# A change to a kernel

A Trainium2 kernel in raw Bass. Each change is traced through the code before it is run; then its result is given, and at the end why.

## The inputs

From the reference program:

~~~python
D_MODEL = 2048
BATCH = 1
SEQ = 256
DEPTH = 1
DEC_BATCH = 8
DEC_SEQ = 4
PAST_LEN = 256
PAGE_SIZE = 128
HEAD_DIM = 128
N_HEADS_TOTAL = D_MODEL // HEAD_DIM
N_HEADS_B = N_HEADS_TOTAL // 2
N_GROUPS_A = N_HEADS_TOTAL - N_HEADS_B
W_B = N_HEADS_B * HEAD_DIM
W_A = N_GROUPS_A * HEAD_DIM
D_MIX = W_A + W_B
CHUNK = 128
MOBA_BLOCK = 256
MOBA_TOPK = 3
MOBA_GATHER_ROWS = 64
NUM_BUCKETS = 32
MAX_DISTANCE = 1024
CONV_W = 3
D_FF = ((8 * D_MODEL // 3 + 127) // 128) * 128
ALPHA = (2 * DEPTH) ** 0.25
BETA = (8 * DEPTH) ** -0.25
LN_EPS = 1e-5
NEG_INF = -1e30
kernel_name = 'hymba_gmlp_moba_convffn_decoder_step'
_drawn_inputs = setup_inputs
def setup_inputs(seed: int = 0) -> dict:
    key = jax.random.key(seed)
    ks = jax.random.split(key, 32)
    f32 = jnp.float32
    n_pages = PAST_LEN // PAGE_SIZE
    n_used = DEC_BATCH * n_pages
    n_phys = n_used + max(1, n_used // 4)
    def nrm(k, shape, s):
        return jax.random.normal(k, shape, f32) * s
    page_table = jax.random.permutation(ks[0], n_phys)[:n_used].reshape(DEC_BATCH, n_pages).astype(jnp.int32)
    return {
        'x_prompt': nrm(ks[1], (BATCH, SEQ, D_MODEL), 1.0),
        'x_sample': nrm(ks[2], (DEC_BATCH, DEC_SEQ, D_MODEL), 1.0),
        'cache_k': nrm(ks[3], (DEPTH, n_phys, PAGE_SIZE, N_HEADS_B, HEAD_DIM), 1.0),
        'cache_v': nrm(ks[4], (DEPTH, n_phys, PAGE_SIZE, N_HEADS_B, HEAD_DIM), 1.0),
        'state_ffn_conv': nrm(ks[5], (DEPTH, DEC_BATCH, CONV_W - 1, 2 * D_FF), 1.0),
        'page_table': page_table,
        'c_prompt': nrm(ks[6], (BATCH, D_MODEL), 1.0),
        'c_sample': nrm(ks[7], (DEC_BATCH, D_MODEL), 1.0),
        'w_ada': nrm(ks[8], (DEPTH, D_MODEL, 6 * D_MODEL), 0.5 * D_MODEL ** -0.5),
        'b_ada': nrm(ks[9], (DEPTH, 6 * D_MODEL), 0.02),
        'w_in': nrm(ks[10], (DEPTH, D_MODEL, 3 * W_B + 2 * W_A), D_MODEL ** -0.5),
        'ln_sgu_g': 1.0 + nrm(ks[11], (DEPTH, W_A), 0.1),
        'ln_sgu_b': nrm(ks[12], (DEPTH, W_A), 0.02),
        'w_s': nrm(ks[13], (DEPTH, N_GROUPS_A, CHUNK, CHUNK), CHUNK ** -0.5),
        'b_s': 1.0 + nrm(ks[14], (DEPTH, N_GROUPS_A, CHUNK), 0.1),
        'rel_bias': nrm(ks[15], (NUM_BUCKETS, N_HEADS_B), 0.5),
        'norm_a_g': 1.0 + nrm(ks[16], (DEPTH, W_A), 0.1),
        'norm_b_g': 1.0 + nrm(ks[17], (DEPTH, W_B), 0.1),
        'w_out': nrm(ks[18], (DEPTH, D_MIX, D_MODEL), BETA * D_MIX ** -0.5),
        'ln1_g': 1.0 + nrm(ks[19], (DEPTH, D_MODEL), 0.1),
        'ln1_b': nrm(ks[20], (DEPTH, D_MODEL), 0.02),
        'w_up': nrm(ks[21], (DEPTH, D_MODEL, 2 * D_FF), D_MODEL ** -0.5),
        'w_conv': nrm(ks[22], (DEPTH, CONV_W, 2 * D_FF), CONV_W ** -0.5),
        'b_conv': nrm(ks[23], (DEPTH, 2 * D_FF), 0.02),
        'w_down': nrm(ks[24], (DEPTH, D_FF, D_MODEL), BETA * D_FF ** -0.5),
        'ln2_g': 1.0 + nrm(ks[25], (DEPTH, D_MODEL), 0.1),
        'ln2_b': nrm(ks[26], (DEPTH, D_MODEL), 0.02),
    }
def setup_inputs(seed=0):
    import zlib
    import numpy as np
    out = dict(_drawn_inputs(seed))
    spreads = {}
    factors = {'ln_sgu_b': 2.905,
     'b_s': 6.115,
     'norm_a_g': 5.522,
     'norm_b_g': 5.584,
     'ln1_b': 2.878,
     'b_conv': 8.0,
     'ln2_b': 2.907}
    for name, (base, spread) in spreads.items():
        noise = np.random.default_rng([zlib.crc32(name.encode()), seed]).standard_normal(out[name].shape)
        drawn = base * np.exp(spread * noise) if base else spread * noise
        out[name] = __import__('jax').numpy.asarray(drawn.astype(out[name].dtype))
    for name, factor in factors.items():
        out[name] = (out[name] * factor).astype(out[name].dtype)
    return out
~~~

## The kernel

This version passes the check below. Parts that the changes do not touch are left out, as marked.

~~~python
import math
from contextlib import ExitStack
import concourse.bass as bass
import numpy as np
from concourse import mybir
F32 = mybir.dt.float32
F32R = mybir.dt.float32r
I32 = mybir.dt.int32
ALU = mybir.AluOpType
ACT = mybir.ActivationFunctionType
AX = mybir.AxisListType
P = 128
D = 2048
SEQ = 256
NSEQ, TOK = 8, 4
SAMP = NSEQ * TOK
ROWS = SEQ + SAMP
HEADS = 8
# ... lines 19 to 21 left out
KT = D // P
FT = FF // P
BUCKETS, MAXDIST = 32, 1024
# ... lines 25 to 29 left out
CW = UW - 2
# ... lines 31 to 101 left out
V_ADA, V_G1, V_B1, V_NA, V_NB, V_G2, V_B2, V_CONV = 0, 96, 112, 128, 136, 144, 160, 176
V_SG = V_CONV + 4 * 2 * FT
V_SB = V_SG + HEADS
V_ALL = V_SB + HEADS
# ... lines 106 to 109 left out
def buckets(n):
    nf = np.maximum(n, 1).astype(np.float32)
    half = BUCKETS // 2
# ... lines 113 to 131 left out
class Steps:
    def __init__(self, eng, sem):
        self.eng, self.sem, self.n, self.it, self.per, self.start = eng, sem, 0, None, 0, 0
    def link(self, ins):
        self.n += 1
        ins.then_inc(self.sem, 1)
        self.eng.wait_ge(self.sem, self.n if self.it is None else self.it * self.per + self.n)
# ... lines 139 to 144 left out
def decoder_layer_program(nc, io, n_phys):
    with ExitStack() as ctx:
        base = (nc.sbuf_base + 31) // 32 * 32
        ctx.enter_context(nc.sbuf_tensor("arena", [P, SBUF_BYTES // 4], F32))
        top = 0
        def place(name, shape, dt=F32, over=None):
            nonlocal top
            size = (4 * int(np.prod(shape[1:])) + 31) // 32 * 32
            offset = top if over is None else over
            if over is None:
                top += size
            assert offset + size <= SBUF_BYTES - 32, (name, offset + size)
            return nc.alloc_sbuf_tensor_at(name, shape, dt, offset=base + offset), offset
        T = KT * ROWS
        xT, _ = place("xT", [P, T])
        hH, o_h = place("hH", [P, T], F32R)
        hL, o_hl = place("hL", [P, T], F32R)
        modT, _ = place("modT", [P, 96 * MODS])
        vec, _ = place("vec", [P, V_ALL])
        cst, _ = place("cst", [P, C_ALL])
        ones, _ = place("ones", [P, P])
        cT, _ = place("cT", [P, KT * 32])
        raw, _ = place("raw", [P, RING * SLAB])
        wH, _ = place("wH", [P, RING * SLAB], F32R)
        wL, _ = place("wL", [P, RING * SLAB], F32R)
        ada, _ = place("ada", [P, RING * 1024])
        adaS, _ = place("adaS", [P, 512])
# ... lines 172 to 174 left out
        small, _ = place("small", [P, 160])
        cw, _ = place("cw", [P, 16])
        pages, _ = place("pages", [1, 16], I32)
        S4, o_s4 = place("S4", [P, 4 * ROWS])
# ... lines 179 to 184 left out
        mix, _ = place("mix", [P, 32 * ROWS], F32R, over=o_proj)
        adaX, _ = place("adaX", [P, 2 * 1024], over=o_h + 4 * H_SLOTS * ROWS)
        adaY, _ = place("adaY", [P, 2 * 1024], over=o_hl + 4 * H_SLOTS * ROWS)
        H32, _ = place("H32", [P, 4 * ROWS], over=o_v)
        hot, _ = place("hot", [BUCKETS + 1, REL_N], over=o_vn)
        rbias, _ = place("rbias", [BUCKETS + 1, HEADS], over=o_vn + 1568)
        bvec, _ = place("bvec", [HEADS, 2 * REL_N], over=o_vn + 1632)
        RRb, _ = place("RRb", [P, ROWS], over=o_vas)
        RRa, _ = place("RRa", [P, SEQ], over=o_hl + 17408)
        RRd, _ = place("RRd", [P, SAMP], over=o_h + 4384)
        VA0, _ = place("VA0", [P, 1024], over=o_h)
        VA1, _ = place("VA1", [P, 1024], over=o_hl)
        Lp, _ = place("Lp", [P, 2 * 384], over=o_va)
        Pp, _ = place("Pp", [P, 2 * 384], over=o_va + 3072)
        PTp, _ = place("PTp", [P, 2 * 384], over=o_va + 6144)
        BS, _ = place("BS", [P, 1024], over=o_vn)
        SG, _ = place("SG", [SAMP, 1024], over=o_s4)
        SH, _ = place("SH", [SAMP, 1024], over=o_past)
        SBi, _ = place("SBi", [P, 2 * ROWS], over=o_h)
        E4, _ = place("E4", [P, 2 * TOK], over=o_h + 2304)
        Qm, _ = place("Qm", [P, 2 * 256], over=o_h + 2336)
        Ls, _ = place("Ls", [P, 2 * ROWS], over=o_h + 4608)
        PTs, _ = place("PTs", [P, 4 * P], over=o_h + 6912)
        TB, _ = place("TB", [P, HEADS * 256], over=o_h + 9216)
        PN, _ = place("PN", [SAMP, 2 * P], over=o_h + 17408)
        KV0, _ = place("KV0", [P, 2048], over=o_hl + 9216)
        KV1, _ = place("KV1", [P, 2048], over=o_hl)
        KV2, _ = place("KV2", [P, 2048], over=o_h + 9216)
        PTm, _ = place("PTm", [P, 2 * 512], over=o_ws)
        OS, _ = place("OS", [P, 2 * P], over=o_bd)
        top = region
        ffH, o_ffH = place("ffH", [P, 16 * ROWS], F32R)
        ffL, o_ffL = place("ffL", [P, 16 * ROWS], F32R)
        U, _ = place("U", [P, 4 * UW])
        CV, o_cv = place("CV", [P, 4 * CW])
# ... lines 220 to 227 stand in the diff
        ps = ctx.enter_context(nc.psum_tensor("ps", [P, 8, 512], F32))
        bias_rows = nc.dram_tensor("bias_rows", [2 * HEADS, REL_N], F32, kind="Internal").ap()
        ident = cst[:, C_ID:C_ID + P]
        KV3, _ = place("KV3", [P, 2048], over=o_v)
        c_rows, _ = place("c_rows", [P, KT * MODS], over=o_v + 4 * 4 * ROWS)
        KV = (KV0, KV1, KV2, KV3)
        def sem(name):
            return ctx.enter_context(nc.semaphore(name))
        raw_in = [sem(f"raw_in{i}") for i in range(RING)]
        ada_in = [sem(f"ada_in{i}") for i in range(ADA_RING)]
        hi_done = sem("hi_done")
        split_done = sem("split_done")
        used = sem("used")
        tile_done = sem("tile_done")
        ada_used = sem("ada_used")
        bank_full = [sem(f"bank_full{i}") for i in range(8)]
        bank_free = [sem(f"bank_free{i}") for i in range(8)]
        dve_step = sem("dve_step")
        small_in, rest_in, bias_in, gate_in, past_in = sem("small_in"), sem("rest_in"), sem("bias_in"), sem("gate_in"), sem("past_in")
        x_in, x_rest_in, c_in = [sem("x_in0"), sem("x_in1"), sem("x_in2")], sem("x_rest_in"), sem("c_in")
        c_zeroed, c_silu, ones_set = sem("c_zeroed"), sem("c_silu"), sem("ones_set")
        adaS_ready = sem("adaS_ready")
        h32_early, h32_first, h32_one, hH_first, h_first = sem("h32_early"), sem("h32_first"), sem("h32_one"), sem("hH_first"), sem("h_first")
        hi_first, lo_first = sem("hi_first"), sem("lo_first")
        h32_ready, hH_ready, h_ready = sem("h32_ready"), sem("hH_ready"), sem("h_ready")
        gelu_ready, ws_ready = sem("gelu_ready"), sem("ws_ready")
        bvec_stored = sem("bvec_stored")
        sgu_in, table_in = sem("sgu_in"), sem("table_in")
        var_ready, va_sd, va_rs, va_ready, gm_ready = sem("var_ready"), sem("va_sd"), sem("va_rs"), sem("va_ready"), sem("gm_ready")
        vas_done = sem("vas_done")
        logit_ready, exp_ready, prob_ready = sem("logit_ready"), sem("exp_ready"), sem("prob_ready")
        kv_in, kv_used = [sem("kv_in0"), sem("kv_in1"), sem("kv_in2"), sem("kv_in3")], sem("kv_used")
        qm_ready, ptm_ready, pages_in, tails_stored = sem("qm_ready"), sem("ptm_ready"), sem("pages_in"), sem("tails_stored")
        s_logit, s_exp, s_prob = sem("s_logit"), sem("s_exp"), sem("s_prob")
        sq_part, sq_ready, m_ready, mH_ready, m_split = (
# ... lines 263 to 269 stand in the diff
            sem("conv_ready"), sem("silu_ready"), sem("ff32_ready"), sem("ffH_ready"), sem("ff_ready"))
        k_stored, v_stored, va_stored, stored = sem("k_stored"), sem("v_stored"), sem("va_stored"), sem("stored")
        taken, done = [1] * 5 + [0] * 3, [0] * 8
        JOBS = {}
        def take(pe, job, bank, it=0, per=0):
            if taken[bank]:
                pe.wait_ge(bank_free[bank], taken[bank] + it * per)
            JOBS[job] = (bank, done[bank], taken[bank], per)
            taken[bank] += 1
            return ps[:, bank, :]
        def fill(ins, job):
            done[JOBS[job][0]] += 1
            ins.then_inc(bank_full[JOBS[job][0]], 1)
        def filled(eng, job, it=0):
            bank, n, _, per = JOBS[job]
            eng.wait_ge(bank_full[bank], n + 1 + it * per)
            return ps[:, bank, :]
        def release(ins, job):
            ins.then_inc(bank_free[JOBS[job][0]], 1)
        def released(eng, job, it=0):
            bank, _, n, per = JOBS[job]
            eng.wait_ge(bank_free[bank], n + 1 + it * per)
        def tile(t, k, lo=0, hi=ROWS):
            return t[:, k * ROWS + lo:k * ROWS + hi]
        def tiles(t, k, n, lo=0, hi=ROWS):
            if isinstance(k, int):
                v = t[:, k * ROWS:(k + n) * ROWS]
            else:
                v = t[:, bass.ds(k * ROWS, n * ROWS)]
            return v.rearrange("p (k c) -> p k c", k=n)[:, :, lo:hi]
        def spread(ap, *dims):
            return bass.AP(ap.tensor, ap.offset, [list(ap.ap[0])] + [list(d) for d in dims])
# ... lines 302 to 334 left out
        def _(pe):
# ... lines 336 to 441 left out
            def sum_squares(job, bank, ready, parts, lo, hi):
                pe.wait_ge(sq_ready, ready)
# ... lines 444 to 447 left out
            def quarter_sums(job, bank, ready, lo, hi):
                pe.wait_ge(sq_ready, ready)
# ... lines 450 to 477 left out
            for i, (c, k, nk, p0, n, start, stop) in enumerate(IN_SLABS):
# ... lines 479 to 484 left out
                banks = [in_bank(c, p0 + t) for t in range(n)]
# ... lines 486 to 491 left out
                    fill(nc.tensor.matmul(b[0:HEADS, 0:REL_N], rbias[:, :], hot[:, :], start=True, stop=True), "bias")
# ... lines 493 to 643 left out
            released(pe, "O 0")
            released(pe, "O 1")
            b = take(pe, "OT", 5)
            nc.tensor.transpose(b[:, 0:P], OS[:, 0:P], ident)
            fill(nc.tensor.transpose(b[:, P:2 * P], OS[:, P:2 * P], ident), "OT")
            def sample_sum(t, kk):
                if t == 1 and kk == 2:
                    sum_squares("sum s", 4, 4, [RRb[:, SEQ:ROWS]], SEQ, ROWS)
            out_slab(15, between=sample_sum)
# ... lines 653 to 658 stand in the diff
                    for t in ((0, 1, 2, 3), (0, 1), (2, 3))[max(g - 2, 0)]:
                        mm = nc.tensor.transpose(b[0:n, t * P:(t + 1) * P], tile(S4, t, r * P, r * P + n), ident)
                    fill(mm, ("rows", ln, g, r))
            def spread_rows(ln):
                pe.wait_ge(ln_root, ln + 1)
                for j in range(2):
                    if j == 1:
                        pe.wait_ge(mean_ready, ln + 1)
                    b = take(pe, ("ln", ln, j), SPREAD_BANKS[ln][j])
                    for r in range(3):
                        n, at = P if r < 2 else SAMP, 142 + 3 * j + r
                        mm = nc.tensor.matmul(b[:, r * P:r * P + n], spread(small[0:n, at:at + 1], [0, P]), ident[0:n, 0:n], start=True, stop=True)
                    fill(mm, ("ln", ln, j))
# ... lines 672 to 686 stand in the diff
                    if g < 3:
                        if g == 0 and j == 0:
                            pe.wait_ge(m_split, 17)
                        products(s, j, lambda kk: mix_hi(8 + 2 * j + kk), lambda kk: mix_lo(8 + 2 * j + kk),
                                 range(4), j == 0, j == 3, taking=lambda t: take(pe, ("out", g, t), t))
                    else:
                        part, k = 2 * (j // 2), 8 + 4 * (j % 2)
                        products(s, j, lambda kk: mix_hi(k + kk), lambda kk: mix_lo(k + kk), (part, part + 1), j % 2 == 0, j % 2 == 1, ktiles=4,
                                 taking=lambda t: take(pe, ("out", 3, part + t), part + t))
# ... lines 696 to 715 left out
            def up_group(s, i0, job, it, per, halves=2, units=None, behind=None, turn=None):
                banks, deep = ([0, 1, 2, 3], 2) if halves == 2 else ([0, 2], 4)
# ... lines 718 to 735 left out
            for ph in range(3):
# ... lines 737 to 758 left out
                else:
                    for g in range(4):
                        for j in range(6):
                            if g == 0:
                                pe.wait_ge(ff_ready, GROUPS_BEFORE[2] + j + 1)
                            if g < 3:
                                products(S_DN[2] + 6 * g + j, 6 * g + j, lambda kk: tile(ffH, 2 * j + kk),
                                         lambda kk: tile(ffL, 2 * j + kk), range(4), j == 0, j == 5, ktiles=2 if j < 5 else 1,
                                         taking=lambda t: take(pe, ("down", 2, g, t), t))
                            else:
                                part, k = 2 * (j // 3), 4 * (j % 3)
                                products(S_DN[2] + 18 + j, 18 + j, lambda kk: tile(ffH, k + kk), lambda kk: tile(ffL, k + kk), (part, part + 1),
                                         j % 3 == 0, j % 3 == 2, ktiles=4 if j % 3 < 2 else 3,
                                         taking=lambda t: take(pe, ("down", 2, 3, part + t), part + t))
                            if g and j == (2 if g < 3 else 0):
# ... lines 774 to 785 stand in the diff
                if not isinstance(s, int) or s >= RING:
                    sp.wait_ge(split_done, s - RING + 1)
                src = source[bass.ds(index, 1), :, :].rearrange("a p c -> (a p) c") if not isinstance(index, int) else source[index, :, :]
                sp.dma_start(raw[:, slot * SLAB:slot * SLAB + cols], src).then_inc(raw_in[slot], 16)
            def load_ada(a, slot):
                up = not isinstance(a, int)
                if up or a >= ADA_RING:
                    sp.wait_ge(ada_used, a - ADA_RING + 1)
                src = io["w_ada"][bass.ds(a, 1), :, :].rearrange("a p c -> (a p) c") if up else io["w_ada"][a, :, :]
                sp.dma_start(ada_slot(slot, up), src).then_inc(ada_in[slot], 16)
            def load_x(k, n):
                sp.dma_start(xT[:, k * ROWS:(k + n) * ROWS], io["xT"][:, k * ROWS:(k + n) * ROWS]).then_inc(x_in[k], 16)
# ... lines 798 to 810 left out
            for i in range(-1, S_UP[0]):
# ... lines 812 to 817 left out
                if issued <= A_LATE < limit:
                    sp.wait_ge(kv_used, 2 * NSEQ)
# ... lines 820 to 831 left out
            with sp.Fori(0, 2) as u:
                for i in range(16):
                    load(u * 16 + (S_UP[0] + i + RING), io["w_up"], u * 16 + (i + RING), i % RING)
                    if i == RING:
                        sp.wait_ge(used, S_UP[0])
# ... lines 837 to 856 left out
                        load(s, io["w_down_tail"], g, s % RING, SLAB // 2)
            for part in range(2):
                for j in range(2):
                    s = S_DN[2] + 18 + 3 * part + j
# ... lines 861 to 872 stand in the diff
            def eps_col(i):
                return small[:, 140 + i:141 + i]
            def hi(s, n4, slot, cols=SLAB):
                act.wait_ge(raw_in[slot], n4 * 16 + 16)
# ... lines 877 to 879 left out
                nc.scalar.activation(wH[:, o:o + cols], raw[:, o:o + cols], ACT.Copy).then_inc(hi_done, 1)
# ... lines 881 to 883 left out
            def ada_copy(upto, bank=6, turn=None, cols=256):
# ... lines 885 to 887 left out
                nc.scalar.activation(adaS[:, 0:cols], ps[:, bank, 0:cols], ACT.Copy).then_inc(adaS_ready, 1)
# ... lines 889 to 891 left out
            def h_hi(p):
                act.wait_ge(h32_ready, p)
                nc.scalar.activation(tiles(hH, 2 * p % H_SLOTS, 2), tiles(H32, p % 2 * 2, 2), ACT.Copy).then_inc(hH_ready, 1)
# ... lines 895 to 904 left out
            def scale_va(r):
                n = P if r < 2 else SAMP
                nc.scalar.activation(va_rows(r), va_rows(r), ACT.Identity, scale=small[0:n, 42 + r:43 + r],
                                     bias=small[0:n, 45 + r:46 + r]).then_inc(va_ready, 1)
# ... lines 909 to 912 left out
            def square_a(lo, hi_col, ready):
                act.wait_ge(gm_ready, ready)
                return nc.scalar.activation(tiles(proj, 32, 8, lo, hi_col), tiles(proj, 24, 8, lo, hi_col), ACT.Square)
            def sgu_step(i):
# ... lines 917 to 933 left out
                if i == 70:
                    act.wait_ge(var_ready, 3)
                    nc.scalar.activation(small[:, 42:45], spread(small[:, 37:38], [2, 3]), ACT.Sqrt, bias=eps_col(0)).then_inc(va_sd, 1)
# ... lines 937 to 958 left out
            def mix_hi_at(k):
                act.wait_ge(m_ready, 1 + k // 4)
                w = width(k)
                nc.scalar.activation(mix_hi(k)[:, 0:w], mixed(k)[:, 0:w], ACT.Copy, scale=vec[:, V_NA + k:V_NA + k + 1]).then_inc(mH_ready, 1)
            def exponentials(h):
# ... lines 964 to 967 left out
                nc.scalar.activation(Pp[:, o + P:o + 384], Lp[:, o + P:o + 384], ACT.Exp, bias=small[:, 51 + 2 * (h % 2):52 + 2 * (h % 2)],
                                     accum_out=small[:, 55 + 2 * (h % 2):56 + 2 * (h % 2)]).then_inc(exp_ready, 1)
# ... lines 970 to 977 left out
            def attention():
# ... lines 979 to 1007 left out
                for hh in range(2):
                    e = nc.scalar.activation(Ls[:, hh * ROWS:(hh + 1) * ROWS], Ls[:, hh * ROWS:(hh + 1) * ROWS], ACT.Exp,
                                             bias=small[:, 58 + hh:59 + hh], accum_out=small[:, 60 + hh:61 + hh])
# ... lines 1011 to 1030 left out
                rows = b[:, 0:256].rearrange("p (h c) -> p h c", h=8)
                nc.scalar.activation(tiles(proj, 8, 8, SEQ, ROWS), rows, ACT.Square).then_inc(sq_part, 1)
# ... lines 1033 to 1036 left out
                nc.scalar.activation(tiles(mix, 8, 8, SEQ, ROWS), tiles(proj, 0, 8, SEQ, ROWS), ACT.Copy).then_inc(mH_ready, 1)
                out_step(16)
            def h_hi_one(k, samples, signal):
# ... lines 1040 to 1044 left out
                nc.scalar.activation(tile(hH, k, SEQ, ROWS), tile(H32, k, SEQ, ROWS), ACT.Copy).then_inc(signal, 1)
# ... lines 1046 to 1052 left out
            nc.scalar.activation(wH[:, 0:SLAB // 2], raw[:, 0:SLAB // 2], ACT.Copy).then_inc(hi_first, 1)
            h_hi_one(0, h32_first, hH_first)
            nc.scalar.activation(wH[:, SLAB // 2:SLAB], raw[:, SLAB // 2:SLAB], ACT.Copy).then_inc(hi_done, 1)
# ... lines 1056 to 1078 left out
            for i in range(3, IN_N + 1):
# ... lines 1080 to 1088 left out
                if i == 9:
                    act.dma_start(xT[:, 4 * ROWS:], io["xT"][:, 4 * ROWS:]).then_inc(x_rest_in, 16)
# ... lines 1091 to 1101 left out
                            unit_copy(TURN_AT[S_OUT + 16 + 4 * g + j])
                        if g and j == 1:
                            copy_sum(g - 1, 0)
                        if g == 3 and j == 3:
                            copy_sum(3, 0)
# ... lines 1107 to 1115 stand in the diff
                    t = 2 * (g - 3)
                    y = nc.scalar.activation(tiles(xT, 12 + t, 2), tiles(S4, t, 2), ACT.Copy)
                y.then_inc(s4_copied, 1)
            out_rest()
            def deviation(ln):
                act.wait_ge(ln_var, ln + 1)
                nc.scalar.activation(small[:, 130:133], spread(small[:, 135:136], [2, 3]), ACT.Sqrt, bias=eps_col(1)).then_inc(ln_sd, 1)
            copy_sum(4, 0)
            deviation(0)
            def h2_of(k):
                s, o = (SC2 + k) * MODS, (SH2 + k) * MODS
                return nc.scalar.activation(tile(H2, k % 4, 0, SEQ), tile(xT, k, 0, SEQ), ACT.Identity,
                                            scale=modT[:, s:s + 1], bias=modT[:, o:o + 1])
            for k in range(2):
                act.wait_ge(xn_ready, k + 1)
# ... lines 1131 to 1133 left out
                nc.scalar.activation(tile(hH, k), tile(H2, k), ACT.Copy).then_inc(h2H, 1)
            for c in range(1, 8):
                act.wait_ge(xn_ready, c + 2)
# ... lines 1137 to 1143 left out
                nc.scalar.activation(tiles(hH, 2 * c, 2), tiles(H2, 2 * (c % 2), 2), ACT.Copy).then_inc(h2H, 1)
# ... lines 1145 to 1148 left out
            def affine(c):
                for k in (2 * c, 2 * c + 1):
                    y = nc.scalar.activation(tile(xT, k), tile(xT, k), ACT.Identity, scale=vec[:, V_G1 + k:V_G1 + k + 1],
                                             bias=vec[:, V_B1 + k:V_B1 + k + 1])
                y.then_inc(x1_ready, 1)
            def up_rows(G, job, it, s_last, td, halves=2):
                banks = [0, 1, 2, 3] if halves == 2 else [0, 2]
# ... lines 1156 to 1167 left out
            def up_silu(G, gg, halves=2):
# ... lines 1169 to 1172 left out
                nc.scalar.activation(tiles(ffH, gg * 2, halves), tiles(Ff, 0, halves), ACT.Copy).then_inc(ffH_ready, 1)
            for ph in range(3):
                s0, td, G0 = S_UP[ph], TD_UP[ph], GROUPS_BEFORE[ph]
                if ph == 0:
                    for u in range(2):
                        for i in range(1, 17):
                            half = i // 8 - 1
# ... lines 1180 to 1206 left out
                        if i == 4:
                            up_silu(G0 + 5, 5, halves=1)
                if ph < 2:
                    with act.Fori(0, 4) as g:
                        for i in range(1, 9):
# ... lines 1212 to 1217 stand in the diff
                            if 0 < q < 24 - AHEAD:
                                s = S_DN[2] + q + AHEAD
# ... lines 1220 to 1245 stand in the diff
            vec_tt, vec_ts, vec_stt = nc.vector.tensor_tensor, nc.vector.tensor_scalar, nc.vector.scalar_tensor_tensor
            def lo(s, slot, cols=SLAB):
                dve.wait_ge(hi_done, s + 1)
                o = slot * SLAB
                vec_tt(wL[:, o:o + cols], raw[:, o:o + cols], wH[:, o:o + cols].bitcast(F32), ALU.subtract).then_inc(split_done, 1)
            def mod_finish(job, bases, it=0, gate=False, n=4):
                def entries(t, base_tile, w, at=0):
                    if isinstance(base_tile, int):
                        return t[:, at + base_tile * w:at + (base_tile + n) * w]
# ... lines 1255 to 1271 left out
            def modulate(p):
# ... lines 1273 to 1276 left out
                scale, shift = mods(16 + k, 2)[1], mods(k, 2)[1]
# ... lines 1278 to 1283 left out
            def modulate_one(k, signal):
# ... lines 1285 to 1288 left out
                vec_tt(dd, dd, mods(k, 1)[1], ALU.add).then_inc(signal, 1)
                vec_ts(tile(H32, k, 0, SEQ), tile(xT, k, 0, SEQ), modT[:, a:a + 1], modT[:, b:b + 1], ALU.mult, ALU.add).then_inc(h32_early, 1)
# ... lines 1291 to 1305 left out
            def h_lo(p):
                dve.wait_ge(hH_ready, p + 1)
                vec_tt(tiles(hL, 2 * p % H_SLOTS, 2), tiles(H32, p % 2 * 2, 2), tiles(hH, 2 * p % H_SLOTS, 2).bitcast(F32), ALU.subtract).then_inc(h_ready, 1)
# ... lines 1309 to 1360 left out
            def sgu_step(i):
# ... lines 1362 to 1373 left out
                if i == 68:
                    steps.link(va_statistics(0, 1))
                    nc.vector.bn_aggr(small[:, 36:38], small[:, 0:12]).then_inc(var_ready, 1)
                if i == 69:
                    va_statistics(1, 1)
                    steps.link(va_statistics(2, 1))
                    nc.vector.bn_aggr(small[:, 38:40], small[:, 12:24]).then_inc(var_ready, 1)
                    nc.vector.bn_aggr(small[0:SAMP, 40:42], small[0:SAMP, 24:36]).then_inc(var_ready, 1)
                if i == 70:
                    dve.wait_ge(va_sd, 1)
                    steps.link(nc.vector.reciprocal(small[:, 42:45], small[:, 42:45]))
                    vec_stt(small[:, 45:48], spread(small[:, 36:37], [2, 3]), -1.0, small[:, 42:45], ALU.mult, ALU.mult).then_inc(va_rs, 1)
# ... lines 1386 to 1460 left out
                    release(nc.vector.tensor_copy(bvec[:, REL_N:2 * REL_N], b[0:HEADS, 0:REL_N]), "bias")
# ... lines 1462 to 1472 left out
            def fold_norm(half):
                k = 8 * half
                shift, scale, temp = mods_from(SH2 + k), mods_from(SC2 + k), mods_from(k)
# ... lines 1476 to 1483 left out
            def logits(h):
# ... lines 1485 to 1492 left out
                nc.vector.tensor_reduce(small[:, m + 1:m + 2], Lp[:, o + P:o + 384], AX.X, ALU.max, negate=True).then_inc(logit_ready, 1)
            def probabilities(h):
# ... lines 1495 to 1498 left out
                vec_ts(Pp[:, o + P:o + 384], Pp[:, o + P:o + 384], small[:, m + 1:m + 2], None, ALU.mult).then_inc(prob_ready, 1)
# ... lines 1500 to 1571 left out
            nc.vector.tensor_reduce(small[:, 58:60], Ls[:, :].rearrange("p (a c) -> p a c", a=2), AX.X, ALU.max, negate=True).then_inc(s_logit, 1)
# ... lines 1573 to 1617 left out
            rows = proj[:, 8 * ROWS:16 * ROWS].rearrange("p (k c) -> p c k", k=8)[:, SEQ:ROWS, :]
            nc.vector.tensor_reduce(RRb[:, SEQ:ROWS], rows, AX.X, ALU.add).then_inc(sq_ready, 1)
# ... lines 1620 to 1627 left out
            vec_tt(tiles(mix, 0, 8, SEQ, ROWS), m, tiles(mix, 8, 8, SEQ, ROWS).bitcast(F32), ALU.subtract).then_inc(m_split, 1)
            out_step(16)
            def residual(g, ln, job, gate_tile, td, s_last, at=0, n=4):
                if ln or g:
                    dve.wait_ge(s4_copied, 5 * ln + g)
                for t in range(n):
# ... lines 1634 to 1636 left out
                    ins = vec_stt(tile(S4, at + t, 0, SEQ), ps[:, at + t, 0:SEQ], modT[:, w * MODS:w * MODS + 1], tile(xT, k, 0, SEQ),
                                  ALU.mult, ALU.add)
                    release(ins, job(at + t))
                released(dve, job(at + n - 1))
                x = tiles(S4, at, n, SEQ, ROWS)
                vec_tt(x, x, tiles(xT, 4 * g + at, n, SEQ, ROWS), ALU.add).then_inc(s4_ready, 1)
            def row_statistics(g, ln):
                lo_col, hi_col = ((0, 512), (0, 256), (256, 512))[max(g - 2, 0)]
                for r in range(3):
# ... lines 1646 to 1660 stand in the diff
                ins.then_inc(ln_var, 1)
                dve.wait_ge(ln_sd, ln + 1)
# ... lines 1663 to 1669 stand in the diff
                steps.link(vec_tt(x, x, spread(b[:, 0:1], [0, 2], [1, ROWS]), ALU.mult))
            def centred(c):
                scaled(0, c)
                shifted(c)
            def shifted(c):
                b = filled(dve, ("ln", 0, 1))
                x = tiles(xT, 2 * c, 2)
                vec_tt(x, x, spread(b[:, 0:1], [0, 2], [1, ROWS]), ALU.add).then_inc(xn_ready, 1)
# ... lines 1678 to 1701 left out
            def first_shift(k):
                vec_tt(tile(xT, k), tile(xT, k), spread_mean, ALU.add).then_inc(xn_ready, 1)
            def first_samples(k):
                dve.wait_ge(xn_ready, k + 1)
                x, samples = by_seq(tiles(xT, k, 1, SEQ, ROWS), 1), by_seq(tiles(H2, k, 1, SEQ, ROWS), 1)
                steps.link(vec_tt(samples, x, mods(SC2 + k, 1)[1], ALU.mult))
                vec_tt(samples, samples, mods(SH2 + k, 1)[1], ALU.add).then_inc(h2_32, 1)
# ... lines 1709 to 1719 left out
            for c in range(1, 8):
                x, samples = by_seq(tiles(xT, 2 * c, 2, SEQ, ROWS), 2), by_seq(tiles(H2, 2 * (c % 2), 2, SEQ, ROWS), 2)
                dve.wait_ge(xn_ready, c + 2)
# ... lines 1723 to 1725 left out
                vec_tt(samples, samples, mods(SH2 + 2 * c, 2)[1], ALU.add).then_inc(h2_32, 1)
# ... lines 1727 to 1729 left out
                vec_tt(tiles(hL, 2 * c, 2), tiles(H2, 2 * (c % 2), 2), tiles(hH, 2 * c, 2).bitcast(F32), ALU.subtract).then_inc(h2_ready, 1)
# ... lines 1731 to 1754 left out
            def gated(G, gg, halves):
# ... lines 1756 to 1758 left out
                rows = lambda x: spread(x[:, :, SEQ + 2:SEQ + 3], [CW, halves], [TOK + 2, NSEQ], [1, TOK])
                vec_tt(tiles(Ff, 0, halves, 0, SEQ), a[:, :, 0:SEQ], v[:, :, 0:SEQ], ALU.mult)
                vec_tt(by_seq(tiles(Ff, 0, halves, SEQ, ROWS), halves), rows(a), rows(v), ALU.mult).then_inc(ff32_ready, 1)
# ... lines 1762 to 1764 left out
            def accumulate(g, ph, td, s_last, which):
                S4d = tiles(S4, 0, 4, SEQ, ROWS)
                for t in which:
                    tile_filled(t, td, s_last)
                    if t == 0:
                        dve.wait_ge(x1_ready, 8)
                        nc.vector.tensor_copy(small[:, 148:152], spread(modT[:, bass.ds(g * (4 * MODS) + G2 * MODS, 1)], [MODS, 4])).then_inc(dve_step, 1)
# ... lines 1772 to 1774 left out
                    if t == 0:
                        dve.wait_ge(dve_step, g + steps.n)
# ... lines 1777 to 1783 left out
            for ph in range(3):
# ... lines 1785 to 1829 left out
                else:
                    for g in range(4):
                        for j in range(6):
# ... lines 1833 to 1836 left out
                            if g == 3 and j % 3 == 2:
                                residual(3, 1, lambda t: ("down", 2, 3, t), G2, TD_DN[2] + 9 + j // 3, S_DN[2] + 18 + j, at=j // 3 * 2, n=2)
                            if 0 < q < 24 - AHEAD:
                                lo(s, s % RING, slab_columns(s))
                            if 0 < g < 3 and j == 3:
                                row_statistics(g - 1, 1)
# ... lines 1843 to 1856 stand in the diff
            pool.sem_inc(tails_ready, 1)
            pool.dma_start(cst[:, 0:P], io["cst"][:, 0:P]).then_inc(small_in, 16)
            pool.dma_start(vec[:, 0:V_G1], io["vec"][:, 0:V_G1]).then_inc(small_in, 16)
            pool.wait_ge(used, 7)
# ... lines 1861 to 1864 left out
            pool.dma_start(vec[:, V_G1:], io["vec"][:, V_G1:]).then_inc(rest_in, 16)
# ... lines 1866 to 1870 left out
            def load_rows(at, name, n):
                pool.dma_start(at[:, :], bass.AP(io[name].tensor, 0, [[0, n], [1, 1024]])).then_inc(sgu_in, 16)
# ... lines 1873 to 1893 left out
            rows = bias_rows.tensor
            pool.dma_start(TB[:, :].rearrange("p (h c) -> p h c", h=HEADS),
                           bass.AP(rows, 0, [[1, P], [REL_N, HEADS], [1, 256]])).then_inc(table_in, 16)
# ... lines 1897 to 1902 left out
            for hh in range(2):
                for t in range(TOK):
                    pool.dma_start(SBi[t:P:TOK, hh * ROWS:hh * ROWS + PAST],
                                   bass.AP(rows, HEADS * REL_N + 4 * hh * REL_N + TOK - 1 - t, [[REL_N, 4], [0, NSEQ], [1, PAST]])).then_inc(table_in, 16)
                    pool.dma_start(E4[t:P:TOK, hh * TOK:(hh + 1) * TOK],
                                   bass.AP(rows, HEADS * REL_N + 4 * hh * REL_N + REL_MAX - t, [[REL_N, 4], [0, NSEQ], [1, TOK]])).then_inc(table_in, 16)
# ... lines 1909 to 1913 left out
            nc.gpsimd.tensor_tensor(VAs[:, :], VAs[:, :], SH[:, :], ALU.add).then_inc(vas_done, 1)
# ... lines 1915 to 1950 left out
                group(g + 4, ("up", 0, "c"), g)
            for ph in (1, 2):
                with pool.Fori(0, UP_GROUPS[ph]) as g:
                    group(g + GROUPS_BEFORE[ph], ("up", ph), g)
# ... lines 1955 to 1960 stand in the diff
            pool.wait_ge(va_stored, 16)
def kernel(**inputs):
    from concourse import bacc
    from concourse.bass_utils import run_bass_kernel_spmd
    a = {k: np.asarray(v) for k, v in inputs.items()}
    f = np.ascontiguousarray
    def rows_t(p, s):
        x = np.concatenate([p.reshape(SEQ, -1), s.reshape(SAMP, -1)], 0)
# ... lines 1969 to 1994 left out
        _, n, first, second = unit
# ... lines 1996 to 1999 left out
        return np.concatenate([w_ada[tile_of(j), cols(t, 4)] for t in (first, second)], 1)
# ... lines 2001 to 2005 left out
    vec = np.concatenate([col(a["b_ada"]), col(a["ln1_g"]), col(a["ln1_b"]), col(a["norm_a_g"]), col(a["norm_b_g"]),
# ... lines 2007 to 2013 left out
    arrays = {
# ... lines 2015 to 2025 left out
        "values": f(a["cache_v"][0].reshape(n_phys, P, -1)),
    }
    outs = {"yT": [P, KT * ROWS], "kvT": [P, 16 * ROWS], "va": [SAMP, 1024], "tails": [P, 2 * FT * 18]}
    nc = bacc.Bacc("TRN2", target_bir_lowering=False, num_devices=1)
    io = {k: nc.dram_tensor(k, v.shape, mybir.dt.from_np(v.dtype), kind="ExternalInput").ap() for k, v in arrays.items()}
    io.update({k: nc.dram_tensor(k, s, F32, kind="ExternalOutput").ap() for k, s in outs.items()})
    decoder_layer_program(nc, io, n_phys)
    r = run_bass_kernel_spmd(nc, [arrays], core_ids=[0]).results[0]
# ... lines 2034 to 2040 stand in the diff
    conv_s = f(tails[:, :, 2:].reshape(P, 2 * FT, NSEQ, 2).transpose(2, 3, 1, 0)).reshape(1, NSEQ, 2, 2 * FF)
    half = HEADS * P
    return (y_p.reshape(1, SEQ, D), y_s.reshape(NSEQ, TOK, D),
            f(kv_p[:, :half]).reshape(1, 1, SEQ, HEADS, P), f(kv_p[:, half:]).reshape(1, 1, SEQ, HEADS, P), conv_p,
            f(kv_s[:, :half]).reshape(1, NSEQ, TOK, HEADS, P), f(kv_s[:, half:]).reshape(1, NSEQ, TOK, HEADS, P),
            np.asarray(r["va"]).reshape(1, NSEQ, TOK, 1024), conv_s)
~~~

## The check

Each version is built for the chip and then run in the instruction-level simulator with its race detector on. The run must end, and the outputs must be finite and agree with the reference within bounds. A version can fail by a data race, a semaphore race, a deadlock, NaN or inf, wrong values, a read of memory that it has not written, or a refusal by the build. The simulator fills memory that was never written with NaN and refuses most reads of bytes that still belong to an earlier tile. The race detector takes semaphore waits and drains, with what follows from them, as order. Queue order serves between TensorE's matmuls and transposes, except in the row-tile case below; on another engine it does not order a compute instruction's write after an earlier compute instruction's read, whatever the distance. It also counts as data races, when nothing orders them, two engines on one PSUM bank and 32-partition quadrant, reads included; two matmuls from different row tiles of one tiling mode into one bank and quadrant; and two Pool instructions in which different Q7 cores both read or both write the same 16 partitions, the cores being counted from each operand's start partition. A wait on an engine's compute instruction covers its earlier compute instructions. Most reads of SBUF or PSUM bytes last written under another tensor's name are refused, padding included.

## Change 1, to the kernel above

~~~diff
--- before.py
+++ after.py
@@ -220,8 +220,10 @@
         SA, o_sa = place("SA", [P, 2 * CW])
         Ff, _ = place("Ff", [P, 2 * ROWS])
         E, _ = place("E", [P, 2 * FT * 18])
-        WN, _ = place("WN", [P, 12 * ROWS], over=o_h)
-        last_rows = [place(f"LR{r}", [n, 512], over=o_hl + 2048 * r)[0] for r, n in enumerate((P, P, SAMP))]
+        Y, _ = place("Y", [P, KT * SEQ], over=o_h)
+        sample_norm, _ = place("SN", [P, 2 * SAMP], over=o_h + 4 * KT * SEQ)
+        RW = [[place(f"RW{g}{r}", [P, 512], over=o_hl + 2048 * (2 * g + r))[0] for r in range(2)] for g in range(4)]
+        YS, _ = place("YS", [P, KT * SAMP], over=o_hl + 2048 * 8)
         H2, _ = place("H2", [P, 4 * ROWS], over=o_sa)
         adaF, _ = place("adaF", [P, 2 * 1024], over=o_ffH + 4 * 8 * ROWS)
         adaG, _ = place("adaG", [P, 2 * 1024], over=o_ffL + 4 * 8 * ROWS)
@@ -263,7 +265,9 @@
             sem("sq_part"), sem("sq_ready"), sem("m_ready"), sem("mH_ready"), sem("m_split"))
         s4_ready, s4_copied = sem("s4_ready"), sem("s4_copied")
         ln_var, ln_sd, ln_root, mean_ready = sem("ln_var"), sem("ln_sd"), sem("ln_root"), sem("mean_ready")
-        xn_ready, x1_ready, w_ready, y_ready, y_last = sem("xn_ready"), sem("x1_ready"), sem("w_ready"), sem("y_ready"), sem("y_last")
+        xn_ready, x1_ready, ya_ready, yd_ready = sem("xn_ready"), sem("x1_ready"), sem("ya_ready"), sem("yd_ready")
+        rows_kept, rows_a, rows_d, xs_ready, sn_ready, ys_step, ys_stored = (
+            sem("rows_kept"), sem("rows_a"), sem("rows_d"), sem("xs_ready"), sem("sn_ready"), sem("ys_step"), sem("ys_stored"))
         h2_prompt, h2_32, h2H, h2_ready = sem("h2_prompt"), sem("h2_32"), sem("h2H"), sem("h2_ready")
         pads_set, past_ready, tails_ready = sem("pads_set"), sem("past_ready"), sem("tails_ready")
         conv_ready, silu_ready, ff32_ready, ffH_ready, ff_ready = (
@@ -653,6 +657,8 @@
             bursts_after(S_OUT + 15)
             def turn_rows(g, ln):
                 pe.wait_ge(s4_ready, 5 * ln + g + 1)
+                if ln and 0 < g < 4:
+                    pe.wait_ge(rows_kept, 2 * g)
                 for r, bank in enumerate((4, 5, 7)):
                     n = P if r < 2 else SAMP
                     b = take(pe, ("rows", ln, g, r), bank)
@@ -672,15 +678,31 @@
             def keep_turning(b, n):
                 for k in range(n):
                     nc.tensor.transpose(b[:, k % 4 * P:(k % 4 + 1) * P], ident, ident)
-            def turn_back(third):
-                for r in range(3):
+            def spread_samples():
+                pe.wait_ge(ln_root, 2)
+                pe.wait_ge(mean_ready, 2)
+                b = take(pe, ("ln", 1, 0), 7)
+                for j in range(2):
+                    at = 142 + 3 * j + 2
+                    mm = nc.tensor.matmul(b[:, j * SAMP:(j + 1) * SAMP], spread(small[0:SAMP, at:at + 1], [0, P]), ident[0:SAMP, 0:SAMP], start=True, stop=True)
+                fill(mm, ("ln", 1, 0))
+            def turn_back(g, r, banks, third=None):
+                if g in (0, 1):
+                    pe.wait_ge(rows_d, 2 * g + r + 1)
+                elif g == 2:
+                    pe.wait_ge(rows_a, r + 1)
+                else:
                     released(pe, ("rows", 1, 4, r))
-                for t in range(4):
-                    b = third if t == 2 else take(pe, ("back", t), (2, 3, 6, 4)[t])
-                    for r in range(3):
-                        n = P if r < 2 else SAMP
-                        mm = nc.tensor.transpose(b[:, r * P:r * P + n], last_rows[r][:, t * P:(t + 1) * P], ident[0:n, 0:n])
-                    fill(mm, ("back", t))
+                for half in range(2):
+                    if r == 0:
+                        b = third if third is not None and half == 0 else take(pe, ("back", g, half), banks[half])
+                    else:
+                        b = ps[:, banks[half], :]
+                    for t in range(2):
+                        k = 2 * half + t
+                        mm = nc.tensor.transpose(b[:, t * SEQ + r * P:t * SEQ + (r + 1) * P], RW[g][r][:, k * P:(k + 1) * P], ident)
+                    if r:
+                        fill(mm, ("back", g, half))
             for g in range(4):
                 for j in range(4):
                     s = S_OUT + 16 + 4 * g + j
@@ -774,12 +796,19 @@
                                 turn_rows(g - 1, 1)
                             if g == 3 and j == 3:
                                 turn_rows(3, 1)
-                    third = take(pe, ("back", 2), 6)
+                    third = take(pe, ("back", 2, 0), 6)
                     keep_turning(third, 5)
                     turn_rows(4, 1)
                     keep_turning(third, 14)
-                    spread_rows(1)
-                    turn_back(third)
+                    spread_samples()
+                    turn_back(0, 0, (0, 1))
+                    turn_back(3, 0, (2, 3))
+                    turn_back(0, 1, (0, 1))
+                    turn_back(3, 1, (2, 3))
+                    turn_back(1, 0, (4, 5))
+                    turn_back(2, 0, (6, 7), third)
+                    turn_back(1, 1, (4, 5))
+                    turn_back(2, 1, (6, 7), third)
         @block.sync
         def _(sp):
             def load(s, source, index, slot, cols=SLAB):
@@ -861,12 +890,11 @@
                     load(s, io["w_down"], 79 + 2 * part + j, s % RING)
                 s = S_DN[2] + 20 + 3 * part
                 load(s, io["w_down_last"], part, s % RING, 6 * P)
-            for c in (0, 1, 2, 3, 4, 6, 5, 7):
-                if c < 6:
-                    sp.wait_ge(y_ready, c + 1)
-                else:
-                    sp.wait_ge(y_last, c - 5)
-                sp.dma_start(io["yT"][:, c * 2 * ROWS:(c + 1) * 2 * ROWS], xT[:, c * 2 * ROWS:(c + 1) * 2 * ROWS]).then_inc(stored, 16)
+            for n in range(4):
+                for ready, g in ((yd_ready, n // 2), (ya_ready, 3 - n // 2)):
+                    c = 2 * g + n % 2
+                    sp.wait_ge(ready, n + 1)
+                    sp.dma_start(io["yT"][:, c * 2 * SEQ:(c + 1) * 2 * SEQ], Y[:, c * 2 * SEQ:(c + 1) * 2 * SEQ]).then_inc(stored, 16)
             sp.wait_ge(stored, 16 * 8)
         @block.scalar
         def _(act):
@@ -1107,9 +1135,7 @@
             def copy_sum(g, ln):
                 act.wait_ge(s4_ready, 5 * ln + g + 1)
                 if ln:
-                    for t in range(4):
-                        k = 4 * g + t
-                        y = nc.scalar.activation(tile(xT, k), tile(S4, t), ACT.Copy, scale=vec[:, V_G2 + k:V_G2 + k + 1])
+                    y = nc.scalar.activation(YS[:, 4 * g * SAMP:4 * (g + 1) * SAMP].rearrange("p (k c) -> p k c", k=4), tiles(S4, 0, 4, SEQ, ROWS), ACT.Copy)
                 elif g < 3:
                     y = nc.scalar.activation(tiles(xT, 4 * g, 4), tiles(S4, 0, 4), ACT.Copy)
                 else:
@@ -1212,6 +1238,11 @@
                             hi_ahead(g * 8 + S_DN[ph], g * 2 + S_DN[ph] // 4, i)
                 else:
                     nc.scalar.activation(small[:, 153:154], eps_col(0), ACT.Sqrt)
+                    def keep_rows(g):
+                        for r in range(2):
+                            released(act, ("rows", 1, g, r))
+                            b = ps[:, (4, 5)[r], :]
+                            nc.scalar.activation(RW[g][r][:, :], b[:, :], ACT.Copy).then_inc(rows_kept, 1)
                     for g in range(4):
                         for j in range(6):
                             q = 6 * g + j
@@ -1220,26 +1251,38 @@
                                 hi(s, s // 4, s % 4, slab_columns(s))
                             if g and j == 0:
                                 copy_sum(g - 1, 1)
+                            if g and j == (3 if g < 3 else 1):
+                                keep_rows(g - 1)
+            act.wait_ge(s4_ready, 10)
+            nc.scalar.activation(YS[:, 12 * SAMP:].rearrange("p (k c) -> p k c", k=4), tiles(S4, 0, 4, SEQ, ROWS), ACT.Copy).then_inc(xs_ready, 1)
             deviation(1)
             act.wait_ge(mean_ready, 2)
-            def scale_last(r):
-                n, b = P if r < 2 else SAMP, filled(act, ("rows", 1, 4, r))
-                release(nc.scalar.activation(last_rows[r][:, :], b[0:n, :], ACT.Identity, scale=small[0:n, 142 + r:143 + r],
-                                             bias=small[0:n, 145 + r:146 + r]), ("rows", 1, 4, r))
-            for r in range(3):
-                scale_last(r)
-            b = filled(act, ("ln", 1, 1))
-            for k in range(12):
-                y = nc.scalar.activation(tile(WN, k), b[:, 0:ROWS], ACT.Identity, scale=vec[:, V_G2 + k:V_G2 + k + 1],
-                                         bias=vec[:, V_B2 + k:V_B2 + k + 1])
-                if k % 2:
-                    y.then_inc(w_ready, 1)
-            for t in range(4):
-                k, b = 12 + t, filled(act, ("back", t))
-                y = nc.scalar.activation(tile(xT, k), b[:, 0:ROWS], ACT.Identity, scale=vec[:, V_G2 + k:V_G2 + k + 1],
-                                         bias=vec[:, V_B2 + k:V_B2 + k + 1])
-                if t % 2:
-                    y.then_inc(y_last, 1)
+            def scale_rows(g, r):
+                if g == 3:
+                    source = filled(act, ("rows", 1, 4, r))
+                else:
+                    act.wait_ge(rows_kept, 2 * g + r + 1)
+                    source = RW[g][r][:, :]
+                ins = nc.scalar.activation(RW[g][r][:, :], source[:, 0:512], ACT.Identity, scale=small[:, 142 + r:143 + r], bias=small[:, 145 + r:146 + r])
+                if g == 3:
+                    release(ins, ("rows", 1, 4, r))
+                else:
+                    ins.then_inc(rows_a, 1)
+            def finish(g):
+                for t in range(4):
+                    k, b = 4 * g + t, filled(act, ("back", g, t // 2))
+                    y = nc.scalar.activation(Y[:, k * SEQ:(k + 1) * SEQ], b[:, t % 2 * SEQ:(t % 2 + 1) * SEQ], ACT.Identity,
+                                             scale=vec[:, V_G2 + k:V_G2 + k + 1], bias=vec[:, V_B2 + k:V_B2 + k + 1])
+                    if t % 2:
+                        y.then_inc(ya_ready, 1)
+            scale_rows(3, 0)
+            b = filled(act, ("ln", 1, 0))
+            nc.scalar.activation(sample_norm[:, :], b[:, 0:2 * SAMP], ACT.Copy).then_inc(sn_ready, 1)
+            scale_rows(3, 1)
+            scale_rows(2, 0)
+            finish(3)
+            scale_rows(2, 1)
+            finish(2)
         @block.vector
         def _(dve):
             steps = Steps(dve, dve_step)
@@ -1646,15 +1689,12 @@
                     n, job, at = P if r < 2 else SAMP, ("rows", ln, g, r), 20 + 30 * r + 6 * g
                     b = filled(dve, job)
                     ins = nc.vector.bn_stats(small[0:n, at:at + 6], b[0:n, lo_col:hi_col])
-                    if ln == 0 or g < 4:
+                    if ln == 0 or g < 4 or r == 2:
                         release(ins, job)
                 return ins
             def normalise(ln):
-                ins = row_statistics(4, ln)
-                if ln:
-                    steps.link(ins)
-                else:
-                    released(dve, ("rows", ln, 4, 2))
+                row_statistics(4, ln)
+                released(dve, ("rows", ln, 4, 2))
                 for r in range(3):
                     n = P if r < 2 else SAMP
                     ins = nc.vector.bn_aggr(small[0:n, 134 + 2 * r:136 + 2 * r], small[0:n, 20 + 30 * r:50 + 30 * r])
@@ -1663,7 +1703,8 @@
                 nc.vector.reciprocal(small[:, 142:145], small[:, 130:133]).then_inc(ln_root, 1)
                 dve.wait_ge(ln_root, ln + 1)
                 vec_stt(small[:, 145:148], spread(small[:, 134:135], [2, 3]), -1.0, small[:, 142:145], ALU.mult, ALU.mult).then_inc(mean_ready, 1)
-                dve.wait_ge(s4_copied, (5, 8)[ln])
+                if ln == 0:
+                    dve.wait_ge(s4_copied, 5)
             def scaled(ln, c):
                 b = filled(dve, ("ln", ln, 0))
                 x = tiles(xT, 2 * c, 2)
@@ -1843,14 +1884,24 @@
                             if g == 3 and j in (1, 4):
                                 row_statistics(2 + j // 4, 1)
             normalise(1)
-            for c in range(3):
-                scaled(1, c)
-            for c in range(6):
-                dve.wait_ge(w_ready, c + 1)
-                x = tiles(xT, 2 * c, 2)
-                vec_tt(x, x, tiles(WN, 2 * c, 2), ALU.add).then_inc(y_ready, 1)
-                if c + 3 < 6:
-                    scaled(1, c + 3)
+            def scale_rows(g, r):
+                dve.wait_ge(rows_kept, 2 * g + r + 1)
+                dve.wait_ge(mean_ready, 2)
+                x = RW[g][r][:, :]
+                vec_ts(x, x, small[:, 142 + r:143 + r], small[:, 145 + r:146 + r], ALU.mult, ALU.add).then_inc(rows_d, 1)
+            def finish(g):
+                for t in range(4):
+                    k, b = 4 * g + t, filled(dve, ("back", g, t // 2))
+                    y = vec_ts(Y[:, k * SEQ:(k + 1) * SEQ], b[:, t % 2 * SEQ:(t % 2 + 1) * SEQ], vec[:, V_G2 + k:V_G2 + k + 1],
+                               vec[:, V_B2 + k:V_B2 + k + 1], ALU.mult, ALU.add)
+                    if t % 2:
+                        y.then_inc(yd_ready, 1)
+            scale_rows(0, 0)
+            scale_rows(0, 1)
+            scale_rows(1, 0)
+            finish(0)
+            scale_rows(1, 1)
+            finish(1)
         @block.gpsimd
         def _(pool):
             copy = nc.gpsimd.tensor_copy
@@ -1955,6 +2006,18 @@
             group(GROUPS_BEFORE[2] + 5, ("up tail",), 0, 1)
             pool.wait_ge(tails_ready, GROUPS_BEFORE[2] + 7)
             pool.dma_start(io["tails"][:, :], E[:, :]).then_inc(tails_stored, 16)
+            pool.wait_ge(s4_copied, 8)
+            pool.wait_ge(xs_ready, 1)
+            pool.wait_ge(sn_ready, 1)
+            ys = YS[:, :].rearrange("p (k c) -> p k c", k=KT)
+            for n, (other, op) in enumerate(((spread(sample_norm[:, 0:1], [0, KT], [1, SAMP]), ALU.mult),
+                                             (spread(sample_norm[:, SAMP:SAMP + 1], [0, KT], [1, SAMP]), ALU.add),
+                                             (spread(vec[:, V_G2:V_G2 + 1], [1, KT], [0, SAMP]), ALU.mult),
+                                             (spread(vec[:, V_B2:V_B2 + 1], [1, KT], [0, SAMP]), ALU.add))):
+                nc.gpsimd.tensor_tensor(ys, ys, other, op).then_inc(ys_step, 1)
+                pool.wait_ge(ys_step, n + 1)
+            pool.dma_start(io["yT"][:, KT * SEQ:], YS[:, :]).then_inc(ys_stored, 16)
+            pool.wait_ge(ys_stored, 16)
             pool.wait_ge(tails_stored, 16)
             pool.wait_ge(k_stored, 16)
             pool.wait_ge(v_stored, 16)
@@ -2034,7 +2097,9 @@
     def rows_of(t, n):
         x = t.reshape(P, n, ROWS).transpose(2, 1, 0).reshape(ROWS, n * P)
         return f(x[:SEQ]), f(x[SEQ:])
-    y_p, y_s = rows_of(np.asarray(r["yT"]), KT)
+    y = np.asarray(r["yT"])
+    y_p = f(y[:, :KT * SEQ].reshape(P, KT, SEQ).transpose(2, 1, 0).reshape(SEQ, D))
+    y_s = f(y[:, KT * SEQ:].reshape(P, KT, SAMP).transpose(2, 1, 0).reshape(SAMP, D))
     kv_p, kv_s = rows_of(np.asarray(r["kvT"]), 16)
     tails = np.asarray(r["tails"]).reshape(P, 2 * FT, 18)
     conv_p = f(tails[:, :, :2].transpose(2, 1, 0)).reshape(1, 1, 2, 2 * FF)
~~~

### Trace

1. Hunks in order.
 - Placement: WN and LR go; Y, SN, RW[4][2] and YS come, over hH and hL.
 - Semaphores: w_ready, y_ready and y_last go; ya_ready, yd_ready, rows_kept, rows_a, rows_d, xs_ready, sn_ready, ys_step and ys_stored come.
 - PE `turn_rows`: a wait on rows_kept for ln 1, g 1 to 3.
 - PE: `spread_samples` on bank 7, and a new `turn_back(g, r, banks, third)`.
 - PE tail: the order of these calls, banks 0 to 7.
 - SP: eight stores from Y, on yd_ready and ya_ready.
 - ACT: `copy_sum` writes YS; `keep_rows`, `scale_rows` and `finish` come.
 - DVE: the r == 2 rows are now always released; `normalise` changes; `scale_rows` and `finish` come.
 - Pool: four tensor_tensor steps over YS and a store. Host: unpacking of yT.

2. Space. T is 16 * 288 = 4608 words, so hH and hL hold 18432 bytes each. Y takes 4 * 16 * 256 = 16384 bytes, and SN follows with 256, ending at 16640. RW takes 8 * 2048 = 16384 in hL, and YS takes 4 * 512 = 2048, ending at 18432 exactly. Nothing spills.

3. Are the row banks 4 and 5 overwritten while ACT keeps them? DVE's `row_statistics` releases ("rows", 1, g, r), and `keep_rows` waits `released(act, ("rows", 1, g, r))` before its Copy, so DVE and ACT do not meet there. The next `turn_rows` waits `pe.wait_ge(rows_kept, 2 * g)`: g=1 needs 2, g=2 needs 4, g=3 needs 6. keep_rows(0), (1) and (2) give 2, 4 and 6. At g=4 no wait is needed, because group 3 stays in the bank: t 0,1 fill columns 0:256 and t 2,3 fill 256:512. It closes.

4. Does ACT read all of group 3 safely? `scale_rows(3, r)` uses `filled(act, ("rows", 1, 4, r))`, and ACT has waited `mean_ready` 2 before it. That follows DVE's last statistics on those banks: `normalise` waits `released(dve, ("rows", ln, 4, 2))` on the r=2 bn_stats, which covers the r=0 and r=1 ones on the same engine. The dropped `steps.link(ins)` is therefore replaced by this wait, and no count of dve_step is needed afterwards in the printed tail.

5. YS. `copy_sum(g, 1)` for g 0 to 2 ends in `y.then_inc(s4_copied, 1)`, so s4_copied goes from 5 to 8, and Pool waits for 8. Group 3 uses `s4_ready` 10 and signals xs_ready. All 16 blocks of 32 columns are written before Pool reads. Each Pool step waits ys_step at n + 1. All operands are SBUF, as Pool needs.

6. Bank accounting in the PE tail. `take` waits `bank_free[bank]` at `taken[bank]` and then adds 1. Bank 7 starts with `taken` 0, so a take there needs as many releases as there were earlier takes in it. Let N be the value at the take of ("ln", 1, 0) in `spread_samples`. The take before it is ("rows", 1, 4, 2) in bank 7, and DVE releases it by the new `or r == 2`. So N is met, and spread_samples runs, filling bank 7 with two 32-column products.

7. The next calls: turn_back(0, 0) takes banks 0 and 1, freed by `residual(3, 1, ...)`, after `rows_d` 1. turn_back(3, 0) takes 2 and 3, after bank 4 is released by ACT's `scale_rows(3, 0)`. turn_back(0, 1) needs rows_d 2; turn_back(3, 1) needs bank 5 released by ACT's scale_rows(3, 1). turn_back(1, 0) needs rows_d 3 and takes 4 and 5, both released by those two. None of these stalls: DVE runs scale_rows (0,0), (0,1), (1,0) before its `finish(0)`.

8. turn_back(2, 0, (6, 7), third): `rows_a` 1 comes from ACT's `scale_rows(2, 0)`, which stands before `finish(3)`. Half 0 uses `third`, already taken in bank 6. Half 1 has `half == 0` false, so `take(pe, ("back", 2, 1), 7)` runs, waiting `bank_free[7]` at N + 1. Who makes release N + 1? It must be the reader of ("ln", 1, 0). That reader is ACT's
 `nc.scalar.activation(sample_norm[:, :], b[:, 0:2 * SAMP], ACT.Copy).then_inc(sn_ready, 1)`.
 It increments sn_ready, not bank_free[7]; no `release(..., ("ln", 1, 0))` stands there. DVE's `scaled(1, c)` calls are deleted, and its new tail touches only the ("back", ...) jobs. Pool waits sn_ready but increments only ys_step and the store's semaphore.

9. Could an extra release of bank 7 from earlier fill the gap? The printed row jobs release once per take, and `taken` gives bank 7 no starting surplus, unlike banks 0 to 4. Other bank 7 jobs lie in lines left out; a surplus there would let later takes start before their readers finish, so none is to be supposed. In the old tail the back jobs used 2, 3, 6 and 4, so a missing release of the spread in another bank could go unnoticed.

10. Consequence. bank_free[7] stays at N and PE stops at N + 1. ("back", 2, 0) and ("back", 2, 1) are filled only at r=1, and turn_back(1, 1) is also behind. DVE's finish(1) waits on ("back", 1, 0) for ever, and ACT's finish(2) likewise. ya_ready halts at 2 and yd_ready at 2, so SP stops at `sp.wait_ge(ready, n + 1)` for n = 2, with 4 stores made. Nothing else releases the wait.

11. Remaining places. The stores' order n 0..3 pairs groups 0,3 then 1,2 with thresholds 1 to 4, matching two increments per finish. Host slices agree with Y at columns 0:4096 and YS after them. DVE and ACT read different banks in `finish`: 0,1 and 4,5 against 2,3 and 6,7.

12. Weighing. Races and space close. The wait on bank 7 lacks its increment on every schedule, so a stop in PE, with ACT, DVE and SP behind it, is the first failure to expect. The one doubt is a hidden surplus on bank_free[7].

Verdict before the run: it deadlocks (chance of passing: 5 in 100).

### Result

The version deadlocked.

~~~text
DeadlockException: Deadlock detected!
simulate(): machine quiescent with 33 timeline(s) still parked — deadlock:
  core 0 I-10492: parked on SemWait { wait: SyncWait { sync_type: semaphore, id: 123, ant_name: Some("bank_full6"), wait_mode: sem_ge_imm, wait_value: Some(5), wait_reg: None }, receive_overhead_ns: 8 }
  core 0 I-12812: parked on SemWait { wait: SyncWait { sync_type: semaphore, id: 121, ant_name: Some("bank_full4"), wait_mode: sem_ge_imm, wait_value: Some(24), wait_reg: None }, receive_overhead_ns: 7 }
  core 0 I-13819: parked on SemWait { wait: SyncWait { sync_type: semaphore, id: 96, ant_name: Some("barrier_Pool_Activation_PE_DVE_SP_gather"), wait_mode: sem_ge_imm, wait_value: Some(4), wait_reg: None }, receive_overhead_ns: 8 }
[cut]
~~~

## Trying a fix

Step 8 of the trace found this fault. The parked wait `bank_full6` at 5 fits ACT's `finish(2)`, and `bank_full4` at 24 fits DVE's `finish(1)`; both stand behind PE's take of bank 7. PE's own line is likely in the cut part. The reader of ("ln", 1, 0) must release the bank.

~~~diff
--- before.py
+++ after.py
@@ -1278,5 +1278,5 @@
             scale_rows(3, 0)
             b = filled(act, ("ln", 1, 0))
-            nc.scalar.activation(sample_norm[:, :], b[:, 0:2 * SAMP], ACT.Copy).then_inc(sn_ready, 1)
+            release(nc.scalar.activation(sample_norm[:, :], b[:, 0:2 * SAMP], ACT.Copy), ("ln", 1, 0))
             scale_rows(3, 1)
             scale_rows(2, 0)
@@ -2009,5 +2009,5 @@
             pool.wait_ge(s4_copied, 8)
             pool.wait_ge(xs_ready, 1)
-            pool.wait_ge(sn_ready, 1)
+            released(pool, ("ln", 1, 0))
             ys = YS[:, :].rearrange("p (k c) -> p k c", k=KT)
             for n, (other, op) in enumerate(((spread(sample_norm[:, 0:1], [0, KT], [1, SAMP]), ALU.mult),
~~~

The ACT copy now gives `bank_free[7]` the increment that the take of ("back", 2, 1) needs, so PE can fill banks 4 to 7. Pool waits for the same count, N + 1, which only that copy completes, and no later release of bank 7 exists. One increment stays on each instruction. The risk is a fault in the tail that the stop hid, in `finish(1)`, `finish(2)` or the last stores; their counts and banks close on a recount. Chance of passing: 88 in 100.

The patched version passed the check.

The run confirms that, with the release in place, PE gets past bank 7 and the stop hid no second fault that the check finds; the patched version was not run on a chip. The patch cures the fault: the copy that reads the bank into `sample_norm` now gives the release that the next take of bank 7 waits for. It gives up no overlap and no part of the change. `sn_ready` stays declared with no use, and could go.

## Why change 1 failed

The rule is the code's own `take`/`release` count: each take of a bank asks for one release more than the take before it, and some instruction has to give that release; it has to be, or be ordered after, the last read of the job before that take, unless PE also waits for that read, as it does on `rows_kept`. A private semaphore on the reader does not raise that count.

In the old tail the printed back jobs used banks 2, 3, 6 and 4; the old spread's banks are left out.

A chip would hang too; the Trainium skill, in "Debugging Trainium Hangs", lists unsatisfiable semaphore waits as a cause (not run).

The trace in hindsight. Step 8 decided it, by looking for release N + 1 and finding `sn_ready` in its place. Step 9 errs in "no starting surplus, unlike banks 0 to 4": `taken` starts at 1 for banks 0 to 4, which asks one release more before the first take, a debt and no surplus. Its remark that the old missing release "could go unnoticed" rests on `SPREAD_BANKS`, which is left out. The deadlock, and the pass of the patched version with one release added, settle the doubt over a hidden surplus on bank_free[7]. Steps 6, 8 and 10 hold.

To carry over. When a change takes a counted PSUM bank again after a job, check that some instruction increments that bank's free semaphore for that job, and that it is, or is ordered after, the last read of that job before the take, or that the taking engine also waits for that read, since a new private semaphore on the reader does not raise that count.
